# A change to a kernel

A Trainium2 kernel in Tile. Each change is traced through the code before it is run; then its result is given, and at the end why.

## The inputs

From the reference program:

~~~python
D_MODEL = 1024
BATCH = 1
SEQ = 1024
DEPTH = 1
PLE_DIM = 256
GRID_W = 64
H_DIFF = 4
DH_DIFF = 64
DV_DIFF = 2 * DH_DIFF
H_NA = 8
DH_NA = 64
WIN_R = 8
WIN_C = 16
N_BUCKETS = 32
MAX_DIST = 128
Q_BLOCK = 128
W_A = H_DIFF * DV_DIFF
W_B = H_NA * DH_NA
D_MIX = W_A + W_B
SPLITS = (
    2 * H_DIFF * DH_DIFF,
    2 * H_DIFF * DH_DIFF,
    W_A,
    W_A,
    W_B,
    W_B,
    W_B,
    W_B,
)
D_IN = sum(SPLITS)
EPS = 1e-6
NEG = -1e30
kernel_name = "hybrid_diffattn_natten_encoder_layer"
_first_inputs = setup_inputs
_narrow_inputs = setup_inputs
~~~

The reference program's inputs, by name, type and shape:

~~~text
x: float32 [1, 1024, 1024]
p: float32 [1, 1, 1024, 256]
norm_g: float32 [1, 1024]
w_in: float32 [1, 1024, 4096]
w_out: float32 [1, 1024, 1024]
q_norm_a: float32 [1, 64]
k_norm_a: float32 [1, 64]
lam_q1: float32 [1, 64]
lam_k1: float32 [1, 64]
lam_q2: float32 [1, 64]
lam_k2: float32 [1, 64]
subln_g: float32 [1, 128]
t5_bias: float32 [32, 4]
q_norm_b: float32 [1, 64]
k_norm_b: float32 [1, 64]
na_rpb: float32 [1, 8, 15, 31]
w_ple_gate: float32 [1, 1024, 1024]
w_ple_proj: float32 [1, 256, 1024]
~~~

## The kernel

This version passes the check below. Parts that the changes do not touch are left out, as marked.

~~~python
from contextlib import ExitStack
import concourse.bass as bass
import concourse.tile as tile
from concourse import mybir
from concourse._compat import with_exitstack
F32 = mybir.dt.float32
F32R = mybir.dt.float32r
I32 = mybir.dt.int32
AF = mybir.ActivationFunctionType
OP = mybir.AluOpType
DRAM = bass.MemoryType.DRAM
PSUM = bass.MemoryType.PSUM
P = 128
D = 1024
S = 1024
D_IN = 4096
EPS = 1e-6
LAM_INIT = 0.8 - 0.6 * 1.0
BIG = 3.0e38
NB2 = 11
COL = dict(qa=0, ka=512, va=1024, za=1536, qb=2048, kb=2560, vb=3072, zb=3584)
COL0 = (0, 8, 24, 40)
WID = (24, 32, 32, 24)
OSC = 2.0 ** -40
FMAX_SC = 2.0 ** 48 * (1.0 - 2.0 ** -24)
def ap_of(t, off, dims):
    return bass.AP(tensor=t.tensor, offset=t.offset + off, ap=[list(d) for d in dims])
def back(t, off, dims):
    return bass.AP(tensor=t.tensor, offset=t.offset + off, ap=[list(t.ap[0])] + [list(d) for d in dims])
@with_exitstack
def layer_kernel(ctx, tc, x, p, ngr, w_in, w_out, gains, lamv, t5p, rpbp, w_gate, w_ple,
                 onehot, pen, sel, out):
    nc = tc.nc
    sb = ctx.enter_context(tc.tile_pool(name="sb", bufs=1))
    psp = ctx.enter_context(tc.tile_pool(name="psp", bufs=1, space=PSUM))
    dr = ctx.enter_context(tc.tile_pool(name="dr", bufs=1, space=DRAM))
    ctx.enter_context(tc.manual_schedule())
    cnt = [0]
    def nm(s):
        cnt[0] += 1
        return f"{s}_{cnt[0]}"
    def T8(shape, dt=F32, n="t8"):
        return sb.tile(shape, dt, name=nm(n), tag="b8", bufs=16)
    def T4(shape, dt=F32, n="t4"):
        return sb.tile(shape, dt, name=nm(n), tag="b4", bufs=8)
    def TA(shape, dt=F32, n="ta"):
        return sb.tile(shape, dt, name=nm(n), tag="a4", bufs=6)
    def T2(shape, dt=F32, n="t2"):
        return sb.tile(shape, dt, name=nm(n), tag="b2", bufs=NB2)
    def T15(shape, dt=F32, n="t15"):
        return sb.tile(shape, dt, name=nm(n), tag="b2", bufs=NB2)
    def TS(shape, dt=F32, n="ts"):
        return sb.tile(shape, dt, name=nm(n), tag="sm", bufs=16)
    def T16(shape, dt=F32, n="t16"):
        return sb.tile(shape, dt, name=nm(n), tag="s16", bufs=5)
    def TN(shape, dt=F32, n="tn"):
        return sb.tile(shape, dt, name=nm(n), tag="nz", bufs=10)
    def CT(shape, dt=F32, n="c"):
        n = nm(n)
        return sb.tile(shape, dt, name=n, tag=n, bufs=1)
    def PS(shape, n="ps"):
        return psp.tile(shape, F32, name=nm(n), tag="ps", bufs=4)
    def PS2(shape, n="ps2"):
        return psp.tile(shape, F32, name=nm(n), tag="ps2", bufs=2)
    def DT(shape, dt=F32, n="d"):
        n = nm(n)
        return dr.tile(shape, dt, name=n, tag=n, bufs=1)
    def raw(a):
        return a.bitcast(F32) if a.dtype == F32R else a
    def ld(o, i):
        return nc.sync.dma_start(raw(o), raw(i))
    def st(o, i):
        return nc.sync.dma_start(raw(o), raw(i))
    def stp(o, i):
        return nc.gpsimd.dma_start(raw(o), raw(i))
# ... lines 76 to 78 left out
    V = nc.vector
    G = nc.gpsimd
    pt_ = T8([P, 8, 256], n="p")
    wpr = T8([P, 2, D], n="wpr")
    wpv = w_ple.rearrange("(k q) d -> q k d", q=P)
    xts = {}
    def load_p(i):
        ld(pt_[:, 2 * i:2 * i + 2], p[i * 256:i * 256 + 256, :].rearrange("(t q) d -> q t d", q=P))
    def load_x(i):
        xt = T8([P, 2, D], n="x")
        for u in range(2):
            t = 2 * i + u
            ld(xt[:, u], x[t * P:(t + 1) * P, :])
            xts[t] = xt[:, u]
    load_p(0)
    for c in range(2):
        for k in range(2):
            ld(wpr[:, k, c * 512:c * 512 + 512], wpv[:, k, c * 512:c * 512 + 512])
    load_x(0)
    ngb = T4([P, D], n="ngb")
    ld(ngb, ap_of(ngr, 0, [[0, P], [1, D]]))
    gv = CT([P, 5], n="gv")
    ld(gv, gains)
    jp = T15([P, P], I32, "jp")
    G.iota(jp, pattern=[[1, P]], base=0, channel_multiplier=-1)
    idn = CT([P, P], n="idn")
    V.tensor_scalar(idn, jp, 0.0, None, op0=OP.is_equal)
    nhalf = CT([P, 16], n="nhalf")
    V.memset(nhalf, -0.5)
    ones = CT([P, 1], n="ones")
    V.memset(ones, 1.0)
    PAIRS = (("kb", "vb"), ("qb", "ka"), ("va", "qa"))
    SEQ = [(pi, n) for pi in range(3) for n in ("P1", "P2")]
    SEQ += [(pi, n) for pi in range(3) for n in ("P5", "P6", "P7", "P4", "P3")]
    LEFT = dict(P1="A11", P2="A12", P6="S2", P5="S1", P3="S4", P7="S3", P4="A22")
    RIGHT = dict(P1=((0, 0),), P2=((1, 0),), P5=((0, 1), (0, 0)), P6=((1, 1),), P7=((0, 0),), P4=((1, 0),),
                 P3=((1, 1),))
    chunks = [(pi, n, k) for pi, n in SEQ for k in range(4)]
    steps = [(pi, n, h) for pi, n in SEQ for h in range(2)]
    raws = {}
    wts = {}
    tk = {}
    def w_load(j):
        if j >= len(chunks):
            return
        pi, n, k = chunks[j]
        raws[j] = []
        for rh, ch in RIGHT[n]:
            r = T2([P, 512], n="wraw")
            c, r0 = COL[PAIRS[pi][ch]], rh * 512 + k * P
            ld(r, w_in[r0:r0 + P, c:c + 512])
            raws[j].append(r)
    def w_sum(j):
        if j >= len(chunks):
            return
        pi, n, k = chunks[j]
        r = raws[j][0]
        if n == "P5":
            G.tensor_tensor(r, r, raws[j][1], op=OP.subtract)
            tk[1, k] = r
        elif n == "P6":
            G.tensor_tensor(r, r, tk.pop((1, k)), op=OP.subtract)
            tk[2, k] = r
        elif n == "P7":
            G.tensor_tensor(r, tk[2, k], r, op=OP.subtract)
        elif n == "P4":
            G.tensor_tensor(r, r, tk.pop((2, k)), op=OP.subtract)
        raws[j] = r
    def w_split(j):
        if j >= len(chunks):
            return
        r = raws.pop(j)
        w = T4([P, 2, 512], F32R, n="w")
        wts[chunks[j]] = w
        act(w[:, 0], r, AF.Copy)
        V.tensor_tensor(w[:, 1], r, w.bitcast(F32)[:, 0], op=OP.subtract)
    psb = {}
    def step_mm(i, k0, k1):
        pi, pr_, h = steps[i]
        new = pr_ not in ("P2", "P4")
        if new and k0 == 0:
            psb[h] = PS2([P, 2, 512], "ips")
        cont = not new
        lh, ll = XA[LEFT[pr_]]
        for k in range(k0, k1):
            w = wts[pi, pr_, k]
            for u in range(2):
                a = (2 * h + u) * P
                ps = psb[h][:, u]
                mm(ps, lh[:, k, a:a + P], w[:, 0], start=(new and k == 0), stop=False, skip_group_check=cont)
                mm(ps, lh[:, k, a:a + P], w[:, 1], start=False, stop=False, skip_group_check=cont)
                mm(ps, ll[:, k, a:a + P], w[:, 0], start=False, stop=(k == 3), skip_group_check=cont)
    U = {}
    ud = [None] + [DT([P, 4, 512], n="ud") for _ in range(2)]
    def u_reload(pi):
        U[0] = T8([P, 4, 512], n="U0")
        ld(U[0], ud[pi])
    def step_evac(i):
        pi, n, h = steps[i]
        ps = psb[h]
        hs = slice(2 * h, 2 * h + 2)
        if n == "P1" and pi == 0:
            if h == 0:
                U[0] = T8([P, 4, 512], n="U0")
            act(U[0][:, hs], ps, AF.Copy)
            return None
        if n == "P5":
            if h == 0:
                U[1] = T8([P, 4, 512], n="U1")
            act(U[1][:, hs], ps, AF.Copy)
            return None
        if n == "P6":
            V.tensor_tensor(U[0][:, hs], ps, U[0][:, hs], op=OP.add)
            G.tensor_tensor(U[1][:, hs], U[1][:, hs], U[0][:, hs], op=OP.add)
            return None
        c = TA([P, 2, 512], n="C")
        if n == "P1":
            act(c, ps, AF.Copy)
            pst.append(lambda: st(ud[pi][:, hs], c))
            return None
        if n == "P2":
            act(c, ps, AF.Copy)
        else:
            V.tensor_tensor(c, ps, U[n != "P4"][:, hs], op=OP.add)
        return PAIRS[pi][n in ("P7", "P3")], (0 if n in ("P2", "P3") else 4) + 2 * h, c
    wph = T8([P, 2, D], F32R, n="wph")
    wpl = T8([P, 2, D], F32R, n="wpl")
    def split_ple(c):
        cs = slice(c * 512, c * 512 + 512)
        for k in range(2):
            act(wph[:, k, cs], wpr[:, k, cs], AF.Copy)
            (G if c else V).tensor_tensor(wpl[:, k, cs], wpr[:, k, cs], wph.bitcast(F32)[:, k, cs], op=OP.subtract)
    def warm(n):
        ps = PS([P, P], "warm")
        for i in range(n):
            mm(ps, idn, idn, start=True, stop=True)
    ppd = [DT([P, D], n="ppd") for _ in range(8)]
    phl = {}
    po = {}
    pst = []
    def ple_t(t):
        tp = PS([P, 2, P], "tp")
        for k in range(2):
            nc.tensor.transpose(tp[:, k], pt_[:, t, k * P:(k + 1) * P], idn)
        h = T15([P, 2, P], F32R, "ph")
        l = T15([P, 2, P], F32R, "pl")
        act(h, tp, AF.Copy)
        V.tensor_tensor(l, tp, h.bitcast(F32), op=OP.subtract)
        phl[t] = (h, l)
    def ple_mm(t, c0=0, c1=2):
        h, l = phl[t]
        if c0 == 0:
            po[t] = TA([P, D], n="pp")
        o = po[t]
        for c in range(c0, c1):
            cs = slice(c * 512, c * 512 + 512)
            ps = PS([P, 512], "pps")
            for i, (a, w) in enumerate(((h, wph), (l, wph), (h, wpl))):
                for k in range(2):
                    mm(ps, a[:, k], w[:, k, cs], start=(i + k == 0), stop=(i + k == 3))
            if c == 0:
                act(o[:, cs], ps, AF.Copy, scale=0.5)
            else:
                V.tensor_scalar(o[:, cs], ps, 0.5, None, op0=OP.mult)
        if c1 == 2:
            pst.append(lambda: st(ppd[t], o))
    def ple_st():
        while pst:
            pst.pop(0)()
    XA = {}
    a21d = DT([P, 2, 4, 512], F32R, n="a21")
    def x_tiles(*names):
        for n in names:
            XA[n] = (T8([P, 4, 512], F32R, n="xh"), T8([P, 4, 512], F32R, n="xl"))
    def xq(kc, hf):
        return XA["A%d%d" % (hf + 1, kc // 4 + 1)]
    def xh(kc, a, b):
        return xq(kc, a // 512)[0][:, kc % 4, a % 512:a % 512 + b - a]
    def xl(kc, a, b):
        return xq(kc, a // 512)[1][:, kc % 4, a % 512:a % 512 + b - a]
    xhats = {}
    def x_norm(t):
        xt = xts.pop(t)
        ss = TS([P, 1], n="xss")
        hat = TA([P, D], n="xhat")
        act(hat, xt, AF.Square, accum_out=ss)
        ms = TS([P, 1], n="xms")
        V.tensor_scalar(ms, ss, 1.0 / D, EPS, op0=OP.mult, op1=OP.add)
        rs = TS([P, 1], n="xrs")
        G.tensor_tensor(rs, ms, nhalf[:, 0:1], op=OP.pow)
        V.scalar_tensor_tensor(hat, xt, rs, ngb, op0=OP.mult, op1=OP.mult)
        xhats[t] = hat
    def split(n, ts, src, low):
        h, l = XA[n]
        act(h[:, :, ts], src, AF.Copy)
        low.tensor_tensor(l[:, :, ts], src, h.bitcast(F32)[:, :, ts], op=OP.subtract)
    def x_trans(t):
        hat = xhats.pop(t)
        u = t % 4
        ts = slice(u * P, u * P + P)
        pt = [PS([P, 4, P], "xtp") for _ in range(2)]
        for b in range(2):
            for k in range(4):
                kc = 4 * b + k
                nc.tensor.transpose(pt[b][:, k], hat[:, kc * P:(kc + 1) * P], idn)
        if t < 4:
            split("A11", ts, pt[0], V)
            split("A12", ts, pt[1], V)
            return
        a21 = T2([P, 4, P], n="xa21")
        s1 = T2([P, 4, P], n="xs")
        act(a21, pt[0], AF.Copy)
        sp = TA([P, 2, 4, P], F32R, n="a21s")
        act(sp[:, 0], pt[0], AF.Copy)
        V.tensor_tensor(s1, pt[1], a21, op=OP.add)
        split("A22", ts, pt[1], V)
        split("S1", ts, s1, V)
        V.tensor_tensor(sp[:, 1], a21, sp.bitcast(F32)[:, 0], op=OP.subtract)
        pst.append(lambda: st(a21d[:, :, :, ts], sp))
        xs[t] = (a21, s1)
    xs = {}
    def x_sums1(t):
        ts = slice((t % 4) * P, (t % 4) * P + P)
        a21, s = xs[t]
        f = lambda n, i: XA[n][i].bitcast(F32)[:, :, ts]
        G.tensor_tensor(s, s, f("A11", 0), op=OP.subtract)
        G.tensor_tensor(s, s, f("A11", 1), op=OP.subtract)
        G.tensor_tensor(a21, f("A11", 0), a21, op=OP.subtract)
        G.tensor_tensor(a21, a21, f("A11", 1), op=OP.add)
    def x_sums2(t):
        ts = slice((t % 4) * P, (t % 4) * P + P)
        a21, s = xs[t]
        f = lambda n, i: XA[n][i].bitcast(F32)[:, :, ts]
        split("S2", ts, s, V)
        split("S3", ts, a21, V)
        G.tensor_tensor(s, f("A12", 0), s, op=OP.subtract)
        G.tensor_tensor(s, s, f("A12", 1), op=OP.add)
    def x_sums3(t):
        ts = slice((t % 4) * P, (t % 4) * P + P)
        split("S4", ts, xs.pop(t)[1], V)
    def x_reload():
        XA["A21"] = (T8([P, 4, 512], F32R, n="xh"), T8([P, 4, 512], F32R, n="xl"))
        for i in range(2):
            ld(XA["A21"][i], a21d[:, i])
    qkd = {n: (DT([4, P, S], F32R, n=n + "h"), DT([4, P, S], F32R, n=n + "l")) for n in ("qa", "ka", "qb", "kb")}
    vad = (DT([S, 512], F32R, n="vah"), DT([S, 512], F32R, n="val"))
    vbd = DT([S, 512], n="vb")
    gk = CT([P, 2], n="gk")
    g64 = lambda v: v.rearrange("p u (g d) -> p (u g) d", d=64)
    def qk_norm1(ps):
        ss = T16([P, 16], n="qss")
        for u in range(2):
            sq = T2([P, 512], n="sq")
            act(sq, ps[:, u], AF.Square)
            V.tensor_reduce(ss[:, 8 * u:8 * u + 8], sq.rearrange("p (g d) -> p g d", d=64), op=OP.add,
                            axis=mybir.AxisListType.X)
        ms = T16([P, 16], n="qms")
        V.tensor_scalar(ms, ss, 1.0 / 64, EPS, op0=OP.mult, op1=OP.add)
        rs = T16([P, 16], n="qrs")
        G.tensor_tensor(rs, ms, nhalf, op=OP.pow)
        return ps, rs
    def qk_norm2(ps, rs):
        V.tensor_tensor(g64(ps), g64(ps), rs[:, :, None].to_broadcast([P, 16, 64]), op=OP.mult)
    def qk_trans(n, t0, qn, us=(0, 1)):
        if us[0] == 0:
            qst[0] = TA([P, 4, 256], F32R, "sth"), TA([P, 4, 256], F32R, "stl")
        sh, sl = qst[0]
        for u in us:
            tp = PS([P, 4, P], "qtp")
            for g in range(4):
                nc.tensor.transpose(tp[:, g], qn[:, u, g * P:(g + 1) * P], idn)
            if n == "qb":
                i0 = lambda r: tp.rearrange("p g (r j c) -> p g r j c", r=2, j=4)[:, :, r]
                sel_ = lambda s, r: s.rearrange("p g (j r c) -> p g j r c", j=4, r=4)[:, :, :, 2 * u + r]
                for r in range(2):
                    act(sel_(sh, r), i0(r), AF.Copy)
                for r in range(2):
                    V.tensor_tensor(sel_(sl, r), i0(r), sel_(sh.bitcast(F32), r), op=OP.subtract)
            else:
                cs = slice(u * P, u * P + P)
                if n[0] == "k":
                    sc = gk[:, 0:1] if n == "ka" else gk[:, 1:2]
                    act(sh[:, :, cs], tp, AF.Copy, scale=sc)
                    V.scalar_tensor_tensor(sl[:, :, cs], tp, sc, sh.bitcast(F32)[:, :, cs],
                                           op0=OP.mult, op1=OP.subtract)
                else:
                    act(sh[:, :, cs], tp, AF.Copy)
                    low = lambda cs=cs, tp=tp: V.tensor_tensor(sl[:, :, cs], tp, sh.bitcast(F32)[:, :, cs],
                                                               op=OP.subtract)
                    if len(us) == 1:
                        zl.append(low)
                    else:
                        low()
        if us[-1] == 1:
            pst.append(lambda: qk_store(n, t0, sh, sl))
    qst = {}
    def qk_store(n, t0, sh, sl):
        for s, d in zip((sh, sl), qkd[n]):
            if n == "qb":
                q4, r0 = t0 // 4, 4 * ((t0 // 2) % 2)
                for g in range(4):
                    st(ap_of(d, g * P * S + q4 * 512 + r0 * 16, [[S, P], [128, 4], [1, 64]]),
                       s[:, g].rearrange("p (j m) -> p j m", j=4))
            else:
                st(d[:, :, t0 * P:(t0 + 2) * P].rearrange("g p s -> p g s"), s)
    def v_evac(n, t0, c):
        if n == "vb":
            pst.append(lambda: st(vbd[t0 * P:(t0 + 2) * P, :].rearrange("(u q) d -> q u d", q=P), c))
        else:
            h = TA([P, 2, 512], F32R, "vah")
            act(h, c, AF.Copy)
            V.tensor_tensor(c, c, h.bitcast(F32), op=OP.subtract)
            for d, v in zip(vad, (h, c)):
                pst.append(lambda d=d, v=v: st(d[t0 * P:(t0 + 2) * P, :].rearrange("(u q) d -> q u d", q=P), v))
    t5z = []
    def t5_zero():
        t5z.append(T2([32, P], n="t5t"))
        V.memset(t5z[0], 0.0)
    def lam_loads():
        t5t = t5z[0]
        lv = T15([P, 4, 64], n="lv")
        ld(lv, ap_of(lamv, 0, [[0, P], [64, 4], [1, 64]]))
        ld(t5t[:, 0:4], t5p)
        selt = T2([32, 256], n="sel")
        ld(selt, sel)
        return lv, t5t, selt
    nlam = CT([P, 1], n="nlam")
    btd = DT([4, 2048], n="btd")
    def lam_and_t5():
        lv, t5t, selt = lam_in
        pr = T15([P, 2, 64], n="lpr")
        V.tensor_tensor(pr, lv[:, 0:4:2], lv[:, 1:4:2], op=OP.mult)
        dt_ = TS([P, 2], n="ldot")
        V.tensor_reduce(dt_, pr, op=OP.add, axis=mybir.AxisListType.X)
        V.tensor_scalar(dt_, dt_, 88.0, None, op0=OP.min)
        ex = TS([P, 2], n="lex")
        act(ex, dt_, AF.Exp)
        lm = TS([P, 1], n="lam")
        V.tensor_tensor(lm, ex[:, 0:1], ex[:, 1:2], op=OP.subtract)
        V.tensor_scalar(lm, lm, LAM_INIT, -1.0, op0=OP.add, op1=OP.mult)
        V.tensor_scalar(nlam, lm, 1e25, -1e25, op0=OP.min, op1=OP.max)
        bt = [T4([4, D], n="bt") for _ in range(2)]
        ps = PS([P, 512], "t5ps")
        mm(ps[:, 0:256], t5t, selt, start=True, stop=True)
        act(bt[0][:, 896:1024], ps[0:4, 0:128], AF.Copy)
        act(bt[1][:, 0:128], ps[0:4, 128:256], AF.Copy)
        V.tensor_copy(bt[0][:, 0:896], ps[0:4, 0:1].to_broadcast([4, 896]))
        V.tensor_copy(bt[1][:, 128:1024], ps[0:4, 255:256].to_broadcast([4, 896]))
        for g in range(2):
            st(btd[:, g * D:(g + 1) * D], bt[g])
    zraw = {}
    zw = {}
    def z_load(col):
        r = T4([P, 8, P], n="zraw")
        ld(r, w_in[:, col:col + P].rearrange("(k q) d -> q k d", q=P))
        zraw[col] = r
    def z_split(col, k0=0, k1=8):
        r = zraw[col]
        if k0 == 0:
            zw[col] = T8([P, 2, 8, P], F32R, n="zw")
        w = zw[col]
        act(w[:, 0, k0:k1], r[:, k0:k1], AF.Copy)
        def low():
            V.tensor_tensor(w[:, 1, k0:k1], r[:, k0:k1], w.bitcast(F32)[:, 0, k0:k1], op=OP.subtract)
        zl.append(low)
    zl = []
    zp = []
    def z_low():
        while zl:
            zl.pop(0)()
    def z_fin():
        while zp:
            zp.pop(0)()
    def z_mm(col, us):
        z_low()
        w = zw[col]
        for hf in range(2):
            a, b = hf * 512, hf * 512 + 512
            ps = PS([P, 512], "zps")
            for kc in range(8):
                mm(ps, w[:, 0, kc], xh(kc, a, b), start=(kc == 0), stop=False)
# ... lines 460 to 465 left out
            def fin(th=th, ps=ps, hf=hf):
                V.scalar_tensor_tensor(th, th, 1.0, ps, op0=OP.add, op1=OP.mult)
                us[hf] = th
                if col < COL["qb"]:
                    st(uad[(col - COL["za"]) // P][:, hf * 512:hf * 512 + 512], th)
# ... lines 471 to 474 left out
    kb = {}
    qb = {}
    Rt = {}
    Vw = {}
    def load_k(pr):
        k1 = T8([P, 2, S], F32R, n="K1")
        h, l = qkd["kb"]
        for (dst, s) in ((k1[0:64], h), (k1[64:128], l), (K2[pr % 2][0:64], h)):
            ld(dst, s[pr].rearrange("(h d) s -> d h s", h=2))
        kb[pr] = k1
    def load_q(pr, R):
        q1 = T4([P, 2, 512], F32R, n="Q1")
        h, l = qkd["qb"]
        for (dst, s) in ((q1[0:64], h), (q1[64:128], h), (Q2[R][0:64], l)):
            ld(dst, s[pr, :, R * 512:(R + 1) * 512].rearrange("(h d) s -> d h s", h=2))
        qb[pr, R] = q1
    def load_r(pr):
        r = []
        for h in range(2):
            t = TA([P, 752], n="R")
            ld(t, ap_of(rpbp, (2 * pr + h) * 23 * 48 + 1, [[48, 8], [1, 16], [1, 752]]))
            r.append(t)
        Rt[pr] = r
    def load_v(pr, R, j):
        w = WID[j]
        v = T15([P, 3, P], n="Vw")
        for m in range(3):
            r0 = 4 * R + 4 * m
            ld(v[0:4 * w, m], ap_of(vbd, (r0 * 64 + COL0[j]) * 512 + pr * P, [[64 * 512, 4], [512, w], [1, P]]))
        Vw[pr, R, j] = v
    na = {}
    def na_s(pr, R, j):
        w = WID[j]
        n = 12 * w
        r0 = 4 if R else 0
        pss = PS2([P, 2, 512], "nsp")
        for h in range(2):
            for i, (q, k) in enumerate(((qb[pr, R], kb[pr]), (Q2[R], K2[pr % 2]))):
                kv = k[:, h].rearrange("p (r c) -> p r c", c=64)[:, r0:r0 + 12, COL0[j]:COL0[j] + w]
                mm(pss[:, h, 0:n].rearrange("p (r c) -> p r c", c=w), q[:, h, j * P:(j + 1) * P], kv,
                   start=(i == 0), stop=(i == 1))
        na[pr, R, j] = pss
    def na_e(pr, R, j):
        w = WID[j]
        n = 12 * w
        U0 = 0 if R else 4
        V0 = 8 if j == 0 else 0
        pss = na[pr, R, j]
        s = TA([P, 2, 384], n="nas")
        z = TN([P, 2], n="naz")
        m = TN([P, 2], n="nam")
        na[pr, R, j] = (s, z)
        for h in range(2):
            V.tensor_tensor_reduce(out=s[:, h, 0:n].rearrange("p (r c) -> p r c", c=w),
                                   in0=pss[:, h, 0:n].rearrange("p (r c) -> p r c", c=w),
                                   in1=back(Rt[pr][h][:, :], (15 - U0) * 48 + 31 - V0, [[-48, 12], [-1, w]]),
                                   scale=-1.0, scalar=BIG,
                                   op0=OP.add, op1=OP.min, accum_out=m[:, h:h + 1])
            act(s[:, h, 0:n], s[:, h, 0:n], AF.Exp, bias=m[:, h:h + 1], scale=-1.0, accum_out=z[:, h:h + 1])
    def na_n(pr, R, j):
        n = 12 * WID[j]
        s, z = na[pr, R, j]
        rz = TN([P, 2], n="narz")
        V.reciprocal(rz, z)
        for h in range(2):
            V.tensor_scalar(s[:, h, 0:n], s[:, h, 0:n], rz[:, h:h + 1], None, op0=OP.mult)
    pts = {}
    def na_t(pr, R, j):
        k4 = 4 * WID[j]
        s = na.pop((pr, R, j))[0]
        tp = PS2([P, 2, 512], "ntp")
        for h in range(2):
            for m in range(3):
                nc.tensor.transpose(tp[0:k4, h, m * P:(m + 1) * P], s[:, h, m * k4:(m + 1) * k4], idn)
        o = T4([P, 2, 3, P], n="PT")
        act(o[0:k4].rearrange("p h m q -> p h (m q)"), tp[0:k4, :, 0:384], AF.Copy)
        pts[pr, R, j] = o
    ybt = {}
    ub = {}
    def na_pv(pr, R, j):
        k4 = 4 * WID[j]
        r = pts.pop((pr, R, j))
        v = Vw.pop((pr, R, j))
        ps = PS([P, P], "npv")
        for m in range(3):
            for h in range(2):
                mm(ps[64 * h:64 * h + 64], v[0:k4, m, 64 * h:64 * h + 64], r[0:k4, h, m],
                   start=(m == 0), stop=(m == 2))
        pvs[pr, R, j] = ps
    pvs = {}
    def na_y(pr, R, j):
        ps = pvs.pop((pr, R, j))
        y = T15([P, 8, 16], n="nay")
        view = lambda a: a.rearrange("p (R r j c) -> p R r j c", R=2, r=8, j=4)[:, R, :, j]
        V.tensor_tensor(y, ps.rearrange("p (r c) -> p r c", c=16),
                        ub[pr][R].rearrange("p (r j c) -> p r j c", r=8, j=4)[:, :, j], op=OP.mult)
        if (R, j) == (0, 0):
            ybt[pr] = T8([P, 2, S], F32R, n="yb")
        t = ybt[pr]
        act(view(t[:, 0]), y, AF.Copy)
        G.tensor_tensor(view(t[:, 1]), y, view(t.bitcast(F32)[:, 0]), op=OP.subtract)
        if (R, j) == (1, 3):
            for i in range(2):
# ... lines 578 to 580 left out
    def na_consts_k():
        for _ in range(2):
            k = T8([P, 2, S], F32R, n="K2")
            for h in range(2):
                cast(k[64:128, h], pen)
            K2.append(k)
    def na_consts_q():
        for R in range(2):
            q = T4([P, 2, 512], F32R, n="Q2")
            for h in range(2):
                cast(q[64:128, h], onehot[:, R * 512:(R + 1) * 512])
            Q2.append(q)
    def load_r0():
        t = T8([P, 2, 752], n="R0")
        Rt[0] = [t[:, h] for h in range(2)]
        for h in range(2):
            ld(t[:, h], ap_of(rpbp, h * 23 * 48 + 1, [[48, 8], [1, 16], [1, 752]]))
    sclw = CT([P, 2], n="sclw")
    wor = {}
    def load_wout(half, kc):
        r = T4([P, D], n="wor")
        ld(r, w_out[half * 512 + kc * P:half * 512 + (kc + 1) * P, :])
        wor[half, kc] = r
    def split_wout(half, kc):
        g, k = divmod(kc, 2)
        if k == 0:
            wo[half, g] = (T8([P, 2, D], F32R, n="woh"), T8([P, 2, D], F32R, n="wol"))
        h, l = wo[half, g]
        sc = sclw[:, half:half + 1]
        r = wor.pop((half, kc))
        act(h[:, k], r, AF.Copy, scale=sc)
        zl.append(lambda: V.scalar_tensor_tensor(l[:, k], r, sc, h.bitcast(F32)[:, k], op0=OP.mult, op1=OP.subtract))
    kd = {}
    qd = {}
    vd = {}
    Td = {}
    def load_kd(h):
        k = T8([P, 2, S], F32R, n="K")
        for i in range(2):
            ld(k[64 * i:64 * i + 64], qkd["ka"][i][h].rearrange("(m d) s -> d m s", m=2))
        kd[h] = k
    def load_qd(h, hf):
        r = []
        for i in range(2):
            q = T4([P, 2, 512], F32R, n="Q")
            for g in range(2):
                ld(q[64 * g:64 * g + 64], qkd["qa"][i][h, :, hf * 512:(hf + 1) * 512].rearrange("(m d) s -> d m s", m=2))
            r.append(q)
        qd[h, hf] = r
    def load_vd(h):
        r = []
        for i in range(2):
            v = T4([P, 8, P], F32R, n="V")
            ld(v, vad[i][:, h * P:(h + 1) * P].rearrange("(k q) d -> q k d", q=P))
            r.append(v)
        vd[h] = r
    def load_t(h):
        t = T8([P, 1920], n="T")
        ld(t, ap_of(btd, h * 2048, [[1, P], [1, 1920]]))
        Td[h] = t
    wo = {}
    def early():
        load_kd(0)
        load_qd(0, 0)
        load_t(0)
    zseq = [("zb", 0), ("zb", 1), ("za", 0), ("zb", 2), ("za", 1), ("zb", 3), ("za", 2), ("za", 3)]
    def z_stream():
        for i, (n, g) in enumerate(zseq):
            col = COL[n] + g * P
            if i + 2 < len(zseq):
                z_load(COL[zseq[i + 2][0]] + zseq[i + 2][1] * P)
            u = {}
# ... lines 653 to 655 left out
            for c in z_mm(col, u):
                k += 1
                if k in (8, 12) and i + 1 < len(zseq):
                    z_split(COL[zseq[i + 1][0]] + zseq[i + 1][1] * P, k - 8, k - 4)
                yield c
    zs = z_stream()
    done = [0]
    def fill(n):
        z_low()
        while done[0] < n:
            c = next(zs, None)
            if c is None:
                return
            done[0] += c
    units = [(pr, R, j) for pr in range(4) for R in range(2) for j in range(4)]
    def pre(i):
        if i >= len(units):
            return
        pr, R, j = units[i]
        if j == 0:
            if R == 0:
                load_q(pr, 1)
            elif pr + 1 < 4:
                load_q(pr + 1, 0)
        if (R, j) == (0, 2) and pr + 1 < 4:
            load_k(pr + 1)
        if (R, j) == (1, 2) and pr + 1 < 4:
            load_r(pr + 1)
        if i + 2 < len(units):
            load_v(*units[i + 2])
    LA = 8
    w_load(0)
    w_load(1)
    load_p(1)
    w_load(2)
    w_load(3)
    load_x(1)
    load_p(2)
    load_p(3)
    load_x(2)
    warm(4)
    ple_t(0)
    warm(4)
    split_ple(0)
    ple_t(1)
    split_ple(1)
    x_tiles("A11", "A12", "A22")
    for j in range(4):
        w_sum(j)
    x_norm(0)
    ple_mm(0)
    ple_t(2)
    w_split(0)
    x_norm(1)
    ple_mm(1)
    ple_t(3)
    w_split(1)
    x_trans(0)
    ple_mm(2)
    ple_st()
    w_split(2)
    x_trans(1)
    x_norm(2)
    ple_mm(3)
    ple_st()
    w_split(3)
    load_x(3)
    for j in range(4, LA):
        w_load(j)
    w_sum(4)
    w_sum(5)
    x_norm(3)
    for i in range(2):
        V.tensor_scalar(gk[:, i:i + 1], gv[:, 2 * i:2 * i + 1], gv[:, 2 * i + 1:2 * i + 2], 0.125,
                        op0=OP.mult, op1=OP.mult)
    def s0():
        ple_t(4)
        x_trans(2)
        ple_mm(4)
        x_norm(4)
        x_trans(3)
    def s1():
        ple_t(5)
        ple_mm(5)
        x_norm(5)
        ple_t(6)
        ple_t(7)
    def s2():
        x_norm(6)
        ple_mm(6)
        x_norm(7)
        ple_mm(7)
        x_tiles("S1")
        x_trans(4)
    def s3():
        x_trans(5)
        x_tiles("S2", "S3")
        x_sums1(4)
    def s4():
        x_sums2(4)
        x_trans(6)
        x_sums1(5)
    def s5():
        x_tiles("S4")
        x_sums3(4)
        x_sums2(5)
        x_trans(7)
        x_sums1(6)
    def s6():
        x_sums3(5)
        x_sums2(6)
        x_sums1(7)
    def s7():
        x_sums3(6)
        x_sums2(7)
    NS = len(steps)
    hooks = {
        0: s0, 1: s1, 2: s2, 3: s3, 4: s4, 5: s5, 6: s6, 7: s7, 8: lambda: x_sums3(7),
        20: lambda: (u_reload(1), t5_zero()),
        22: lambda: lam_in.extend(lam_loads()),
        24: lambda: lam_and_t5(),
        30: lambda: u_reload(2),
        NS - 7: x_reload,
        NS - 5: lambda: na_consts_k(),
        NS - 3: lambda: (load_k(0), load_r0()),
        NS - 2: lambda: (na_consts_q(), load_q(0, 0), z_load(COL["zb"])),
        NS - 1: lambda: (load_v(0, 0, 0), load_v(0, 0, 1), z_split(COL["zb"], 0, 4), z_split(COL["zb"], 4, 8),
                         pre(0), z_load(COL["zb"] + P)),
    }
    lam_in = []
    normed = []
    for i in range(len(steps) + 2):
        w_load(LA + 2 * i)
        if i < len(steps):
            step_mm(i, 0, 2)
        ready, normed = normed, []
        got = step_evac(i - 1) if 0 < i <= len(steps) else None
        w_split(4 + 2 * i)
        for n, t0, c, rs in ready:
            qk_norm2(c, rs)
        if got:
            n, t0, c = got
            if n[0] == "v":
                v_evac(n, t0, c)
            else:
                normed.append((n, t0, c, qk_norm1(c)[1]))
        w_load(LA + 1 + 2 * i)
        if i in hooks:
            hooks[i]()
        if i < len(steps):
            step_mm(i, 2, 3)
        if i == len(steps):
            na_s(*units[0])
            na_e(*units[0])
            na_n(*units[0])
        for n, t0, c, rs in ready:
            qk_trans(n, t0, c)
        w_split(5 + 2 * i)
        w_sum(6 + 2 * i)
        w_sum(7 + 2 * i)
        if i < len(steps):
            step_mm(i, 3, 4)
        ple_st()
    z_low()
    ple_st()
    V.tensor_scalar(sclw[:, 0:1], gv[:, 4:5], 0.5 * (1.0 - LAM_INIT), None, op0=OP.mult)
    V.memset(sclw[:, 1:2], 0.5)
    yaT = []
    xpd = [DT([P, D], n="xpd") for _ in range(8)]
    def load_yb(t):
        yt = T4([P, 2, 4, P], F32R, n="ybt")
        for i in range(2):
            ld(yt[:, i], ybd[i][:, :, t * P:(t + 1) * P].rearrange("g p s -> p g s"))
        return yt
    def load_xr(t, c):
        xt = T2([P, 512], n="xr")
        ld(xt, x[t * P:(t + 1) * P, c * 512:(c + 1) * 512])
        return xt
    def outb():
        nxt = load_yb(0)
        xn = load_xr(0, 0)
        yield 0
        woh, wol = [wo[1, g][0] for g in range(2)], [wo[1, g][1] for g in range(2)]
        for t in range(8):
# ... lines 840 to 842 left out
            for c in range(2):
                cs = slice(c * 512, c * 512 + 512)
                xt = xn
                if (t, c) != (7, 1):
                    xn = load_xr(t + c, 1 - c)
                ps = PS([P, 512], "obp")
                for k in range(4):
                    wh, wl = woh[k // 2][:, k % 2, cs], wol[k // 2][:, k % 2, cs]
# ... lines 851 to 853 left out
                    if k < 3:
                        yield 3
                ev = T2([P, 512], n="oev")
                act(ev, ps, AF.Copy)
                G.tensor_tensor(ev, ev, xt, op=OP.add)
                st(xpd[t][:, cs], ev)
                yield 3
    ob = outb()
    def fillb(n):
        while n > 0:
            c = next(ob, None)
            if c is None:
                return
            n -= c
    sd = {}
    def d_s(i, m):
# ... lines 870 to 876 left out
        ps = PS2([P, S], "dsp")
        for c in range(2):
            cs = slice(c * 512, c * 512 + 512)
            for g in range(2):
                mm(ps[:, cs], q[g][:, m, u * P:(u + 1) * P], k[:, cs], start=(g == 0), stop=(g == 1))
        tls.append(ps)
    def d_e(i, m):
        h, qt = divmod(i, 8)
        tls, z = sd[i]
        ps = tls[m]
        s = TA([P, S], n="s")
        mx = TS([P, 1], n="dm")
        tls[m] = (s,)
        V.tensor_tensor_reduce(out=s, in0=ps, in1=back(Td[h][:, :], 1919 - (896 - P * qt), [[-1, S]]), scale=-1.0,
                               scalar=BIG, op0=OP.add, op1=OP.min, accum_out=mx)
        act(s, s, AF.Exp, bias=mx, scale=-1.0, accum_out=z[:, m:m + 1])
    rzs = {}
    def d_a(i):
        (s1, s2), z = [v[0] for v in sd[i][0]], sd[i][1]
        if i % 2 == 0:
            rzs[i // 2] = TS([P, 2, 2], n="drz")
        rz = rzs[i // 2][:, i % 2]
        V.reciprocal(rz, z)
        c = TS([P, 1], n="dc")
        V.tensor_scalar(c, rz[:, 1:2], z[:, 0:1], nlam, op0=OP.mult, op1=OP.mult)
        act(s2, s2, AF.Copy, scale=c)
        G.tensor_tensor(s1, s1, s2, op=OP.add)
    aT = {}
    tps = {}
    def d_t(i, g):
        if i % 2 == 0 and g == 0:
            aT[i // 2] = (T8([P, 8, 256], F32R, n="aTh"), T8([P, 8, 256], F32R, n="aTl"))
        ah, al = aT[i // 2]
        s1 = sd[i][0][0][0]
        if g:
            sd.pop(i)
        cs = slice((i % 2) * P, (i % 2) * P + P)
        tp = PS([P, 4, P], "dtp")
        for k in range(4):
            kc = 4 * g + k
            nc.tensor.transpose(tp[:, k], s1[:, kc * P:(kc + 1) * P], idn)
        act(ah[:, 4 * g:4 * g + 4, cs], tp, AF.Copy)
        tps[i, g] = tp
    def d_l(i, g):
        ah, al = aT[i // 2]
        cs = slice((i % 2) * P, (i % 2) * P + P)
        V.tensor_tensor(al[:, 4 * g:4 * g + 4, cs], tps.pop((i, g)), ah.bitcast(F32)[:, 4 * g:4 * g + 4, cs],
                        op=OP.subtract)
    pvst = {}
    uts = {}
    def load_u(pi):
        h, q2 = divmod(pi, 4)
        uts[pi] = T15([P, 256], n="ut")
        ld(uts[pi], uad[h, :, q2 * 256:(q2 + 1) * 256])
    def d_pv(pi, k0):
        h, q2 = divmod(pi, 4)
        ah, al = aT[pi]
        vh, vl = vd[h]
        if k0 == 0:
            pvst[pi] = (PS([P, 512], "dpv"), uts.pop(pi))
        ps = pvst[pi][0][:, 0:256]
        for k in range(k0, k0 + 4):
# ... lines 939 to 941 left out
        if k0:
            aT.pop(pi)
    def d_pv2(pi):
        pb, ut = pvst[pi]
        ps = pb[:, 0:256]
        oc = T15([P, 256], n="oc")
        V.tensor_tensor(oc, ps, ut, op=OP.mult)
        sq = T15([P, 256], n="osq")
        act(sq, ps, AF.Square, scale=OSC)
        pvst[pi] = (oc, sq)
    fst = {}
    def d_ss(pi):
        oc, sq = pvst[pi]
        ps = PS([P, 512], "dss")
        for j in range(2):
            mm(ps[:, j:j + 1], sq[:, j * P:(j + 1) * P], ones, start=True, stop=True)
        fst[pi] = ps
    def d_f(pi):
        t = TS([P, 2], n="ft")
        V.tensor_tensor(t, fst[pi][:, 0:2], rzs[pi][:, :, 0], op=OP.mult)
        fst[pi] = t
    def d_f2(pi):
        f = TS([P, 2], n="f")
        t = fst[pi]
        r1 = rzs.pop(pi)[:, :, 0]
        G.tensor_tensor(t, t, r1, op=OP.mult)
        ind = TS([P, 2], n="ind")
        G.tensor_scalar(ind, t, FMAX_SC, OSC, op0=OP.is_le, op1=OP.mult)
        G.tensor_scalar(t, t, 1.0 / P, EPS * OSC * OSC, op0=OP.mult, op1=OP.add)
        G.tensor_tensor(f, t, nhalf[:, 0:2], op=OP.pow)
        G.tensor_tensor(ind, ind, r1, op=OP.mult)
        G.tensor_tensor(f, f, ind, op=OP.mult)
        fst[pi] = f
    def d_fb(pi):
        f = fst[pi]
        pb = PS([P, 512], "dfb")
        ps = pb[:, 0:256].rearrange("p (a b) -> p a b", a=2)
        for j in range(2):
            nc.tensor.transpose(ps[:, j], f[:, j:j + 1].to_broadcast([P, P]), idn)
        fst[pi] = pb
    def d_y(pi):
        h, q2 = divmod(pi, 4)
        oc, _ = pvst.pop(pi)
        ps = fst.pop(pi)[:, 0:256]
        y = T15([P, 256], n="y")
        V.tensor_tensor(y, oc, ps, op=OP.mult)
        if q2 == 0 and h % 2 == 0:
            yaT.append((T8([P, 2, S], F32R, n="yah"), T8([P, 2, S], F32R, n="yal")))
        yh, yl = yaT[h // 2]
        cs = slice(q2 * 256, q2 * 256 + 256)
        act(yh[:, h % 2, cs], y, AF.Copy)
        G.tensor_tensor(yl[:, h % 2, cs], y, yh.bitcast(F32)[:, h % 2, cs], op=OP.subtract)
# ... lines 994 to 996 left out
    def load_wg(kc):
        wgr[kc] = T4([P, D], n="wgr")
        ld(wgr[kc], w_gate[kc * P:(kc + 1) * P, :])
    def split_wg(kc):
        if kc % 2 == 0:
            wgh.append(T8([P, 2, D], F32R, n="wgh"))
            wgl.append(T8([P, 2, D], F32R, n="wgl"))
        r = wgr.pop(kc)
        h, l = wgh[kc // 2], wgl[kc // 2]
        act(h[:, kc % 2], r, AF.Copy)
        zl.append(lambda: V.tensor_tensor(l[:, kc % 2], r, h.bitcast(F32)[:, kc % 2], op=OP.subtract))
# ... lines 1008 to 1023 left out
        V.tensor_tensor(xt, pss, xt, op=OP.add)
        x1[t] = xt
    def x1_trans(t):
        xt = x1[t]
        h = T4([P, 8, P], F32R, n="x1h")
        l = T4([P, 8, P], F32R, n="x1l")
        for g in range(2):
            tp = PS([P, 4, P], "x1p")
            for k in range(4):
                kc = 4 * g + k
                nc.tensor.transpose(tp[:, k], xt[:, kc * P:(kc + 1) * P], idn)
            act(h[:, 4 * g:4 * g + 4], tp, AF.Copy)
            V.tensor_tensor(l[:, 4 * g:4 * g + 4], tp, h.bitcast(F32)[:, 4 * g:4 * g + 4], op=OP.subtract)
        x1T[t] = (h, l)
# ... lines 1038 to 1055 left out
    NI = 32
    def pre_d(i):
        if i >= NI:
            return
        h, qt = divmod(i, 8)
        if qt == 1:
            load_qd(h, 1)
        if qt == 3:
            load_vd(h)
        if qt == 5 and h + 1 < 4:
            load_qd(h + 1, 0)
            load_kd(h + 1)
            load_t(h + 1)
    NU = len(units)
    RATE = 10.0
# ... lines 1071 to 1102 left out
    NP = NI // 2
# ... lines 1104 to 1118 left out
    WSPLIT = {(4, 0): [(1, 2)], (4, 1): [(1, 3)], (31, 0): [(0, 0)], (31, 1): [(0, 1)], (32, 0): [(0, 2)], (32, 1): [(0, 3)]}
# ... lines 1120 to 1204 left out
def kernel(**inputs):
# ... lines 1206 to 1225 left out
    for n, v in arr.items():
# ... lines 1227 to 1229 left out
        args.append(nc.dram_tensor(f"in_{n}_dram", v.shape, dt, kind="ExternalInput").ap())
    args.append(nc.dram_tensor("out_0_dram", (S, D), F32, kind="ExternalOutput").ap())
# ... lines 1232 to 1236 left out
~~~

## The check

Each version is built for the chip and then run in the instruction-level simulator with its race detector on. The run must end, and the outputs must be finite and agree with the reference within bounds. A version can fail by a data race, a semaphore race, a deadlock, NaN or inf, wrong values, a read of memory that it has not written, or a refusal by the build. The simulator fills memory that was never written with NaN and refuses most reads of bytes that still belong to an earlier tile. Tile gives a tile its slot at its first write; tiles of one tag take their slots in the order in which the code first writes them, while other ready work may be reordered; a deadlock over slots is found when the kernel is built.

## Change 1, to the kernel above

~~~diff
--- before.py
+++ after.py
@@ -107,12 +107,11 @@
     V.memset(nhalf, -0.5)
     ones = CT([P, 1], n="ones")
     V.memset(ones, 1.0)
-    PAIRS = (("kb", "vb"), ("qb", "ka"), ("va", "qa"))
-    SEQ = [(pi, n) for pi in range(3) for n in ("P1", "P2")]
-    SEQ += [(pi, n) for pi in range(3) for n in ("P5", "P6", "P7", "P4", "P3")]
+    PAIRS = (("kb", "vb"), ("ka", "qa"), ("qb", "va"))
+    SEQ = [(pi, "P2") for pi in range(3)]
+    SEQ += [(pi, n) for pi in range(3) for n in ("P1", "P6", "P7", "P4", "P5", "P3")]
     LEFT = dict(P1="A11", P2="A12", P6="S2", P5="S1", P3="S4", P7="S3", P4="A22")
-    RIGHT = dict(P1=((0, 0),), P2=((1, 0),), P5=((0, 1), (0, 0)), P6=((1, 1),), P7=((0, 0),), P4=((1, 0),),
-                 P3=((1, 1),))
+    RIGHT = dict(P1=((0, 0),), P2=((1, 0),), P6=((1, 1), (0, 1)), P7=(), P4=((1, 0),), P5=((1, 1),), P3=())
     chunks = [(pi, n, k) for pi, n in SEQ for k in range(4)]
     steps = [(pi, n, h) for pi, n in SEQ for h in range(2)]
     raws = {}
@@ -132,30 +131,44 @@
         if j >= len(chunks):
             return
         pi, n, k = chunks[j]
-        r = raws[j][0]
-        if n == "P5":
-            G.tensor_tensor(r, r, raws[j][1], op=OP.subtract)
-            tk[1, k] = r
-        elif n == "P6":
-            G.tensor_tensor(r, r, tk.pop((1, k)), op=OP.subtract)
-            tk[2, k] = r
+        if n == "P6":
+            r, o = raws[j]
+            G.tensor_tensor(r, r, o, op=OP.subtract)
+            t = tk["b11", k]
+            G.tensor_tensor(t, t, r, op=OP.add)
+            tk["t3", k], tk["t2", k] = r, t
+            raws[j] = t
         elif n == "P7":
-            G.tensor_tensor(r, tk[2, k], r, op=OP.subtract)
+            raws[j] = tk.pop(("t3", k))
         elif n == "P4":
-            G.tensor_tensor(r, r, tk.pop((2, k)), op=OP.subtract)
-        raws[j] = r
+            r = raws[j][0]
+            G.tensor_tensor(r, r, tk["t2", k], op=OP.subtract)
+            raws[j] = r
+        elif n == "P5":
+            r, t = raws[j][0], tk.pop(("t2", k))
+            G.tensor_tensor(t, r, t, op=OP.subtract)
+            tk["b22", k] = r
+            raws[j] = t
+        elif n == "P3":
+            raws[j] = tk.pop(("b22", k))
+        else:
+            raws[j] = raws[j][0]
     def w_split(j):
         if j >= len(chunks):
             return
+        pi, n, k = chunks[j]
         r = raws.pop(j)
+        if n == "P1":
+            tk["b11", k] = r
         w = T4([P, 2, 512], F32R, n="w")
         wts[chunks[j]] = w
         act(w[:, 0], r, AF.Copy)
-        V.tensor_tensor(w[:, 1], r, w.bitcast(F32)[:, 0], op=OP.subtract)
+        low = G if n in ("P1", "P3") and (pi, n) != (0, "P1") else V
+        low.tensor_tensor(w[:, 1], r, w.bitcast(F32)[:, 0], op=OP.subtract)
     psb = {}
     def step_mm(i, k0, k1):
         pi, pr_, h = steps[i]
-        new = pr_ not in ("P2", "P4")
+        new = pr_ in ("P2", "P1", "P5")
         if new and k0 == 0:
             psb[h] = PS2([P, 2, 512], "ips")
         cont = not new
@@ -168,39 +181,37 @@
                 mm(ps, lh[:, k, a:a + P], w[:, 0], start=(new and k == 0), stop=False, skip_group_check=cont)
                 mm(ps, lh[:, k, a:a + P], w[:, 1], start=False, stop=False, skip_group_check=cont)
                 mm(ps, ll[:, k, a:a + P], w[:, 0], start=False, stop=(k == 3), skip_group_check=cont)
-    U = {}
-    ud = [None] + [DT([P, 4, 512], n="ud") for _ in range(2)]
-    def u_reload(pi):
-        U[0] = T8([P, 4, 512], n="U0")
-        ld(U[0], ud[pi])
+    X, Y = {}, {}
+    ud = [DT([P, 4, 512], n="ud") for _ in range(3)]
+    c11 = {}
+    def u_load(i):
+        pi, n, h = steps[i]
+        c11[h] = TA([P, 2, 512], n="C")
+        ld(c11[h], ud[pi][:, 2 * h:2 * h + 2])
     def step_evac(i):
         pi, n, h = steps[i]
         ps = psb[h]
         hs = slice(2 * h, 2 * h + 2)
-        if n == "P1" and pi == 0:
+        if n in ("P6", "P7"):
+            u, b = (X, "X") if n == "P6" else (Y, "Y")
             if h == 0:
-                U[0] = T8([P, 4, 512], n="U0")
-            act(U[0][:, hs], ps, AF.Copy)
+                u[0] = T8([P, 4, 512], n=b)
+            act(u[0][:, hs], ps, AF.Copy)
             return None
-        if n == "P5":
-            if h == 0:
-                U[1] = T8([P, 4, 512], n="U1")
-            act(U[1][:, hs], ps, AF.Copy)
-            return None
-        if n == "P6":
-            V.tensor_tensor(U[0][:, hs], ps, U[0][:, hs], op=OP.add)
-            G.tensor_tensor(U[1][:, hs], U[1][:, hs], U[0][:, hs], op=OP.add)
-            return None
+        if n == "P1":
+            c = c11.pop(h)
+            V.tensor_tensor(c, ps, c, op=OP.add)
+            return PAIRS[pi][0], 2 * h, c
         c = TA([P, 2, 512], n="C")
-        if n == "P1":
+        if n == "P2":
             act(c, ps, AF.Copy)
             pst.append(lambda: st(ud[pi][:, hs], c))
             return None
-        if n == "P2":
+        if n == "P4":
             act(c, ps, AF.Copy)
-        else:
-            V.tensor_tensor(c, ps, U[n != "P4"][:, hs], op=OP.add)
-        return PAIRS[pi][n in ("P7", "P3")], (0 if n in ("P2", "P3") else 4) + 2 * h, c
+            return PAIRS[pi][0], 4 + 2 * h, c
+        V.tensor_tensor(c, ps, (Y if n == "P5" else X)[0][:, hs], op=OP.add)
+        return PAIRS[pi][1], (4 if n == "P5" else 0) + 2 * h, c
     wph = T8([P, 2, D], F32R, n="wph")
     wpl = T8([P, 2, D], F32R, n="wpl")
     def split_ple(c):
@@ -285,8 +296,8 @@
             split("A11", ts, pt[0], V)
             split("A12", ts, pt[1], V)
             return
-        a21 = T2([P, 4, P], n="xa21")
-        s1 = T2([P, 4, P], n="xs")
+        a21 = xsum[1][:, u]
+        s1 = xsum[0][:, u]
         act(a21, pt[0], AF.Copy)
         sp = TA([P, 2, 4, P], F32R, n="a21s")
         act(sp[:, 0], pt[0], AF.Copy)
@@ -295,27 +306,28 @@
         split("S1", ts, s1, V)
         V.tensor_tensor(sp[:, 1], a21, sp.bitcast(F32)[:, 0], op=OP.subtract)
         pst.append(lambda: st(a21d[:, :, :, ts], sp))
-        xs[t] = (a21, s1)
-    xs = {}
+    xsum = []
+    def xv(t):
+        ts = slice((t % 4) * P, (t % 4) * P + P)
+        return ts, xsum[0][:, t % 4], lambda n, i: XA[n][i].bitcast(F32)[:, :, ts]
     def x_sums1(t):
-        ts = slice((t % 4) * P, (t % 4) * P + P)
-        a21, s = xs[t]
-        f = lambda n, i: XA[n][i].bitcast(F32)[:, :, ts]
+        ts, s, f = xv(t)
+        a21 = xsum[1][:, t % 4]
         G.tensor_tensor(s, s, f("A11", 0), op=OP.subtract)
         G.tensor_tensor(s, s, f("A11", 1), op=OP.subtract)
         G.tensor_tensor(a21, f("A11", 0), a21, op=OP.subtract)
         G.tensor_tensor(a21, a21, f("A11", 1), op=OP.add)
+    def x_splits(t):
+        ts, s, f = xv(t)
+        split("S2", ts, s, V)
+        split("S3", ts, xsum[1][:, t % 4], V)
     def x_sums2(t):
-        ts = slice((t % 4) * P, (t % 4) * P + P)
-        a21, s = xs[t]
-        f = lambda n, i: XA[n][i].bitcast(F32)[:, :, ts]
-        split("S2", ts, s, V)
-        split("S3", ts, a21, V)
+        ts, s, f = xv(t)
         G.tensor_tensor(s, f("A12", 0), s, op=OP.subtract)
         G.tensor_tensor(s, s, f("A12", 1), op=OP.add)
-    def x_sums3(t):
-        ts = slice((t % 4) * P, (t % 4) * P + P)
-        split("S4", ts, xs.pop(t)[1], V)
+    def x_split4(t):
+        ts, s, f = xv(t)
+        split("S4", ts, s, V)
     def x_reload():
         XA["A21"] = (T8([P, 4, 512], F32R, n="xh"), T8([P, 4, 512], F32R, n="xl"))
         for i in range(2):
@@ -328,7 +340,7 @@
     def qk_norm1(ps):
         ss = T16([P, 16], n="qss")
         for u in range(2):
-            sq = T2([P, 512], n="sq")
+            sq = PS([P, 512], "sq")
             act(sq, ps[:, u], AF.Square)
             V.tensor_reduce(ss[:, 8 * u:8 * u + 8], sq.rearrange("p (g d) -> p g d", d=64), op=OP.add,
                             axis=mybir.AxisListType.X)
@@ -687,12 +699,11 @@
     w_load(0)
     w_load(1)
     load_p(1)
+    load_x(1)
     w_load(2)
     w_load(3)
-    load_x(1)
     load_p(2)
     load_p(3)
-    load_x(2)
     warm(4)
     ple_t(0)
     warm(4)
@@ -707,6 +718,9 @@
     ple_t(2)
     w_split(0)
     x_norm(1)
+    load_x(2)
+    w_load(4)
+    w_load(5)
     ple_mm(1)
     ple_t(3)
     w_split(1)
@@ -720,7 +734,7 @@
     ple_st()
     w_split(3)
     load_x(3)
-    for j in range(4, LA):
+    for j in range(6, LA):
         w_load(j)
     w_sum(4)
     w_sum(5)
@@ -732,8 +746,8 @@
         ple_t(4)
         x_trans(2)
         ple_mm(4)
+        x_trans(3)
         x_norm(4)
-        x_trans(3)
     def s1():
         ple_t(5)
         ple_mm(5)
@@ -741,40 +755,52 @@
         ple_t(6)
         ple_t(7)
     def s2():
+        x_tiles("S1")
+        xsum.extend([T8([P, 4, 4, P], n="xsum"), T8([P, 4, 4, P], n="xa")])
+        x_trans(4)
+        ple_mm(6)
         x_norm(6)
-        ple_mm(6)
+    def s3():
+        x_tiles("S2", "S3")
+        x_trans(5)
+        x_sums1(4)
         x_norm(7)
         ple_mm(7)
-        x_tiles("S1")
-        x_trans(4)
-    def s3():
-        x_trans(5)
-        x_tiles("S2", "S3")
-        x_sums1(4)
     def s4():
-        x_sums2(4)
+        x_splits(4)
         x_trans(6)
         x_sums1(5)
     def s5():
-        x_tiles("S4")
-        x_sums3(4)
-        x_sums2(5)
+        x_splits(5)
         x_trans(7)
         x_sums1(6)
     def s6():
-        x_sums3(5)
+        x_splits(6)
+        x_sums1(7)
+        x_tiles("S4")
+        u_load(6)
+    def s7():
+        x_splits(7)
+        x_sums2(4)
+        u_load(7)
+    def s8():
+        x_sums2(5)
         x_sums2(6)
-        x_sums1(7)
-    def s7():
-        x_sums3(6)
+        x_split4(4)
+    def s9():
         x_sums2(7)
+        x_split4(5)
+        x_split4(6)
     NS = len(steps)
     hooks = {
-        0: s0, 1: s1, 2: s2, 3: s3, 4: s4, 5: s5, 6: s6, 7: s7, 8: lambda: x_sums3(7),
-        20: lambda: (u_reload(1), t5_zero()),
+        0: s0, 1: s1, 2: s2, 3: s3, 4: s4, 5: s5, 6: s6, 7: s7, 8: s8, 9: s9, 10: lambda: x_split4(7),
+        18: lambda: u_load(18),
+        19: lambda: u_load(19),
+        20: lambda: t5_zero(),
         22: lambda: lam_in.extend(lam_loads()),
         24: lambda: lam_and_t5(),
-        30: lambda: u_reload(2),
+        30: lambda: u_load(30),
+        31: lambda: u_load(31),
         NS - 7: x_reload,
         NS - 5: lambda: na_consts_k(),
         NS - 3: lambda: (load_k(0), load_r0()),
@@ -785,12 +811,13 @@
     lam_in = []
     normed = []
     for i in range(len(steps) + 2):
+        w_sum(LA - 2 + 2 * i)
+        w_sum(LA - 1 + 2 * i)
         w_load(LA + 2 * i)
         if i < len(steps):
             step_mm(i, 0, 2)
         ready, normed = normed, []
         got = step_evac(i - 1) if 0 < i <= len(steps) else None
-        w_split(4 + 2 * i)
         for n, t0, c, rs in ready:
             qk_norm2(c, rs)
         if got:
@@ -799,7 +826,9 @@
                 v_evac(n, t0, c)
             else:
                 normed.append((n, t0, c, qk_norm1(c)[1]))
+        w_split(4 + 2 * i)
         w_load(LA + 1 + 2 * i)
+        ple_st()
         if i in hooks:
             hooks[i]()
         if i < len(steps):
@@ -808,14 +837,11 @@
             na_s(*units[0])
             na_e(*units[0])
             na_n(*units[0])
+        w_split(5 + 2 * i)
+        if i < len(steps):
+            step_mm(i, 3, 4)
         for n, t0, c, rs in ready:
             qk_trans(n, t0, c)
-        w_split(5 + 2 * i)
-        w_sum(6 + 2 * i)
-        w_sum(7 + 2 * i)
-        if i < len(steps):
-            step_mm(i, 3, 4)
-        ple_st()
     z_low()
     ple_st()
     V.tensor_scalar(sclw[:, 0:1], gv[:, 4:5], 0.5 * (1.0 - LAM_INIT), None, op0=OP.mult)
~~~

### Trace

1. The hunks in order.
 - PAIRS, SEQ, RIGHT: new product order P2 x3, then P1,P6,P7,P4,P5,P3 per pair.
 - w_sum, w_split: `tk` keys b11, t3, t2, b22 over `b2` tiles; some low parts move to GpSimd.
 - step_mm: new groups are P2, P1, P5.
 - u_load, step_evac: `ud` has 3 DRAM tensors, C tiles in `a4`, X and Y in `b8`.
 - x_trans, x_sums*, x_splits, x_split4: `xsum`, two `b8` tiles, replace eight `b2` tiles.
 - qk_norm1: `sq` goes to PSUM tag `ps`.
 - Prologue and hooks: load_x, w_load and x_norm moved, s0 and s2..s9 rewritten.
 - Main loop: w_sum first, w_split later, ple_st before the hooks, qk_trans last.

2. Right operands. P6: r = B22, o = B12; `subtract(r, r, o)` gives T3 = B22-B12, and t = B11+T3 = T2. P7 takes T3. P4: B21-T2. P5: B22-T2 = B12-B11 = T1. P3 takes B22. All five are the Winograd operands, with P4's sign turned.

3. Left operands and sums. S1 = A21+A22, S2 = S1-A11, S3 = A11-A21, S4 = A12-S2. The bank starts at P1; P6 and P7 continue it. X = P1+P6, Y = X+P7, and P4 adds A22(B21-T2), which is C21: `PAIRS[pi][0], 4 + 2 * h`. P5 starts anew: P5+Y = C22. P3 continues: P5+P3+X = C12, at row 0. P1 plus stored P2 is C11. The row and column tags agree.

4. Do the PSUM groups survive? `start=(new and k == 0)` is true only on a group's first matmul, and each u has its own 2 KiB bank. The Trainium skill (PSUM page) says a first_mm matmul clears a whole bank by quadrants; no other group starts in a live psb bank. At step 8 P6 h0 writes what evac(6), at i=7, has read. New P5 at step 14 takes h0's pair, last read by evac(12) at i=13. The tile dependencies order both.

5. Are the keys in `tk` set before use? w_sum(16), (17) run at i=5; w_split(12), (13) ran at i=4 and set b11. Middle: w_sum(28) at i=11 overwrites t2 in place; w_split(16), which read it, was at i=6, and w_sum(24) at i=9. Last: w_sum(80..83) pop b22 from w_sum(76..79). P7 and P3 load nothing: `raws[j] = []` is replaced before the split. Chunk 4m+3 is split by the end of i=2m-1, before step 2m. No index is missed.

6. P2 round trip. evac(0), (1) at i=1,2 queue stores, flushed by the ple_st of the same trip. u_load(6) comes at i=6 and evac(6) pops c11[0] at i=7; u_load(7) precedes evac(7) at i=8. Pairs 1 and 2 use 18/19 and 30/31 likewise. Queue order would not order the DRAM read after the write, but Tile tracks `ud` accesses and supplies the wait on the store's completion.

7. Left tiles in time. A12 blocks 0,1 exist before step 0, and 2,3 by hook 0. `xsum` is extended before x_trans(4). x_splits(4..7) run at hooks 4..7, before step 8 needs S2. x_sums2(4) is at 7, (5),(6) at 8, (7) at 9, each after its x_splits, so S2 is split before s becomes S4. x_split4(7) at hook 10 precedes step 16. sp reads a21 before x_sums1 changes it.

8. `b2`, 11 slots. Load 19 meets four B11, two summed T3, and two P6 pairs: 10. Loads 24 to 31 meet 9. With ph/pl the early peak is 9. At i=22 the t5t, lv and sel tiles join 9, making 12; i=23 also reaches 12. Is this a cycle? sel's DMA waits for w_split(49), whose raw tile is loaded and whose `b4` slot is free (6 live); w_load(54), (55) wait for splits 50, 51, which need no later sync DMA. At i=24 the lpr tile is the eleventh. The older order reached 13 at its lpr on the same accounting (T2 four, P7 three, P4 two, lv, t5t, sel, pr), so temporary overcommitment alone is not fatal; here there is no cycle.

9. `b8`, 16 slots. At hook 2: x3, wph, wpl, A11, A12, A22, S1, xsum, xa make 13. At s4: 14 after x3, wph, wpl go. At s8 xa is gone and S4 comes: 15. X at i=9: 16. xsum ends at hook 10, then Y at i=11: 16. At i=35: six A tiles, S1, S4, S3, X, Y = 14, plus A21 = 16. At 37 S3 is gone and two K2 come: 16. At 39 K1 and R0 want 18, while S1 ends with step_mm(39, 3, 4). That matmul needs chunks 76..79, long split, and no DMA behind K1. S1's two slots serve exactly K1 and R0.

10. `a4`, 6 slots, and `b4`, 8. i=3 holds hat5, hat6, sp, po and a C: 5, then the flush. In norm trips: pending sth/stl, old C, new C = 4; after the flush a u_load and a new pair make 5. va at i=39 peaks at 5. ngb now lives to hook 3: with chunks 6..10 it makes 6. At i=24 two bt tiles join five w tiles. None is exceeded.

11. `sq` in PSUM: [P,512] fp32 is one bank. ScalarE may write fp32 there and VectorE reads it as its single PSUM input. `ps` holds four banks and `ps2` four, eight in all, as before. A GpSimd read would be illegal, but `rs` and `ms` are SBUF. GpSimd's low part reads r and w, both SBUF. `s1 = pt[1] + a21` has one PSUM input.

12. Later consumers. qb rows 4..7 come from evac(36), (37), are transposed at i=38,39 and stored by i=40; load_q(0,1) is at hook 41. load_q(0,0) at 40 needs rows from i=31,32. kb and vb belong to pair 0. The last va evacuation is at i=42 and its stores flush in that trip. ple_st's move to before the hooks leaves trans stores one trip later, with the final ple_st still after the loop. z_stream and z_mm are partly left out; printed lines show A11, A12, A22, A21 kept alive for them.

13. `s16`, 5 slots: three tiles for a norm plus the older rs make 4 at most, and norm2 of the older runs first.

14. Weighing: no certain fault appears. The riskiest new access is K1's load at i=39 into a full `b8` tag, closed by `step_mm(i, 3, 4)` releasing S1 without any sync DMA behind it; next is the sel load at i=22, closed by w_split(49). The algebra and key order hold. The forecast is a pass, with slot deadlock as the main remaining risk.

Verdict before the run: it passes the check (chance of passing: 84 in 100).

### Result

The version passed the check.

## Why change 1 passed

A near version deadlocked:

~~~text
DeadlockException: Deadlock detected!
Tile xa21_212_819 (needed by I-820, InstActivation from kernel.py::301) is waiting for a slot of tag 'b2' of pool 'sb' (bufs=11); all of that tag's slots are held by wraw_150_525, wraw_154_545, wraw_170_612, wraw_174_632, wraw_191_705, wraw_196_727, wraw_203_777, wraw_204_779, wraw_208_799, wraw_209_801, xa21_200_748.
If the tiles on a line above must be live at the same time, raise bufs= for their tag or give some of them another tag.
  line 1260, in kernel: with tile.TileContext(nc) as tc:
~~~

From that version to this one:

~~~diff
--- before.py
+++ after.py
@@ -297,5 +297,5 @@
             split("A12", ts, pt[1], V)
             return
-        a21 = T2([P, 4, P], n="xa21")
+        a21 = xsum[1][:, u]
         s1 = xsum[0][:, u]
         act(a21, pt[0], AF.Copy)
@@ -307,6 +307,4 @@
         V.tensor_tensor(sp[:, 1], a21, sp.bitcast(F32)[:, 0], op=OP.subtract)
         pst.append(lambda: st(a21d[:, :, :, ts], sp))
-        xs[t] = a21
-    xs = {}
     xsum = []
     def xv(t):
@@ -315,5 +313,5 @@
     def x_sums1(t):
         ts, s, f = xv(t)
-        a21 = xs[t]
+        a21 = xsum[1][:, t % 4]
         G.tensor_tensor(s, s, f("A11", 0), op=OP.subtract)
         G.tensor_tensor(s, s, f("A11", 1), op=OP.subtract)
@@ -323,5 +321,5 @@
         ts, s, f = xv(t)
         split("S2", ts, s, V)
-        split("S3", ts, xs.pop(t), V)
+        split("S3", ts, xsum[1][:, t % 4], V)
     def x_sums2(t):
         ts, s, f = xv(t)
@@ -759,5 +757,5 @@
     def s2():
         x_tiles("S1")
-        xsum.append(T8([P, 4, 4, P], n="xsum"))
+        xsum.extend([T8([P, 4, 4, P], n="xsum"), T8([P, 4, 4, P], n="xa")])
         x_trans(4)
         ple_mm(6)
@@ -814,4 +812,6 @@
     normed = []
     for i in range(len(steps) + 2):
+        w_sum(LA - 2 + 2 * i)
+        w_sum(LA - 1 + 2 * i)
         w_load(LA + 2 * i)
         if i < len(steps):
@@ -839,6 +839,4 @@
             na_n(*units[0])
         w_split(5 + 2 * i)
-        w_sum(LA - 2 + 2 * i)
-        w_sum(LA - 1 + 2 * i)
         if i < len(steps):
             step_mm(i, 3, 4)
~~~

The tight point is `b2` (11 slots) at trip 5. There `w_load(18)` and `w_load(19)` each fetch two tiles. In the near version the held list fits four B11 tiles (wraw_150, 154, 170, 174), the r tiles of chunks 16 and 17 (191, 196), the pairs of 18 and 19 (203, 204, 208, 209) and `xa21_200`: 10 + 1 = 11. The names are matched to chunks by their spacing, so this mapping is likely.

`xa21_212` is then likely x_trans(7)'s tile, and I-820 its `act(a21, pt[0], AF.Copy)`. A slot could come from `w_sum(18)`, but that stands on GpSimd in trip 6, after `x_sums1(7)`, which reads this tile. `xa21_200` is freed only by `x_splits(6)`, whose ScalarE copies follow I-820. The deciding rule is in the message: all slots of the tag are held. The cycle comes from the code.

Here `a21 = xsum[1][:, u]` takes the waiter out of `b2`. `w_sum(LA - 2 + 2 * i)` and `w_sum(LA - 1 + 2 * i)` at the trip's head free both o tiles of chunks 16 and 17 before load 18 in code order, so load 19 peaks at 4 + 2 + 4 = 10. Either edit alone was not run. The second `b8` tile fits: 16 slots at most until hook 39.

On a chip. No chip run of this version is shown, and a pass in the simulator leaves that open.

The trace in hindsight. Step 8 decided it: "four B11, two summed T3, and two P6 pairs: 10" recounts to 4 + 2 + 4, and it holds because w_sum(16) and w_sum(17) now precede load 18. It did not say that the late sums would give 12 before any xa21. Step 9's 13, 14, 15, 16, 16 and the 18 wanted at hook 39, with S1's two slots released, also recount. Step 14 ranked K1's load and the sel load as riskiest; the near version broke at trip 5 instead. The result settles the doubts on slots in steps 8 and 9, on this checker. Step 12 left z_stream and z_mm open as partly left out.

To carry over. When a change reorders loads and in-place sums over one slot tag, list the live tiles at the widest load, and check whether the instruction that would free a slot sits on its engine behind a reader of the waiting tile.
